# A change to a kernel

A Trainium2 kernel in Tile. Each change is traced through the code before it is run; then its result is given, and at the end why.

## The inputs

From the reference program:

~~~python
D_MODEL = 1024
BATCH = 1
SEQ = 1024
DEPTH = 1
CHUNK = 64
SUB = 16
N_SUB = CHUNK // SUB
EPS = 1e-6
A_HEADS = 8
A_DK = 128
A_KEY = A_HEADS * A_DK
A_DV = D_MODEL // A_HEADS
B_HEADS = 4
B_KEY = D_MODEL // 2
B_DK = B_KEY // B_HEADS
B_DV = D_MODEL // B_HEADS
B_RANK = 16
B_GATE_NORM = 16.0
C_HEADS = 8
C_DK = 128
C_KEY = C_HEADS * C_DK
C_DV = D_MODEL // C_HEADS
C_CONV = 4
C_QKV = 2 * C_KEY + D_MODEL
D_FF = 4 * D_MODEL
N_BRANCH = 3
SPLITS = (A_KEY, A_KEY, D_MODEL, D_MODEL,
          B_KEY, B_KEY, D_MODEL, B_RANK, D_MODEL,
          C_QKV, C_HEADS, C_HEADS, D_MODEL,
          N_BRANCH * D_MODEL)
N_IN = 2 * A_KEY + 2 * D_MODEL + 2 * B_KEY + 2 * D_MODEL + B_RANK + C_QKV + 2 * C_HEADS + D_MODEL + N_BRANCH * D_MODEL
_first_inputs = first_inputs
_narrow_inputs = first_inputs
D_MIX = D_MODEL
HEAD_DIM = 64
A_WIDTH = 3 * D_MIX // 8
A_HEADS_2 = A_WIDTH // HEAD_DIM
A_BLOCK = 128
B_WIDTH = 3 * D_MIX // 8
B_HEADS_2 = B_WIDTH // HEAD_DIM
def setup_inputs(seed=0):
    out = dict(first_inputs(seed))
    for name, value in second_inputs(seed + 1).items():
        if name != "x":
            out[name + "_2"] = value
    return out
def setup_inputs(seed=0):
    import zlib
    import numpy as np
    out = dict(_drawn_inputs(seed))
    spreads = {}
    factors = {'norm_mix_g_2': 8.0,
     'a_v_norm_g_2': 8.0,
     'a_spatial_w_2': 2.679,
     'a_spatial_b_2': 8.0,
     'b_conv_b_2': 8.0,
     'b_rg_w_2': 8.0,
     'b_rg_b_2': 64.0,
     'b_ig_w_2': 7.202,
     'b_ig_b_2': 64.0,
     'b_lambda_2': 4.785,
     'c_a_re_2': 64.0,
     'c_a_im_2': 39.048,
     'c_log_dt_2': 6.667,
     'c_b_re_2': 58.112,
     'c_b_im_2': 59.992,
     'c_c_re_2': 57.696,
     'c_c_im_2': 60.248,
     'c_glu_w_2': 7.092,
     'c_glu_b_2': 8.0,
     'mix_out_norm_g_2': 8.0,
     'norm_ffn_g_2': 8.0,
     'router_group_w_2': 4.708,
     'router_group_b_2': 8.0,
     'router_expert_w_2': 5.799,
     'router_expert_b_2': 64.0,
     'expert_w_gate_2': 4.708,
     'expert_w_up_2': 4.353,
     'expert_w_down_2': 4.366,
     'final_norm_g_2': 8.364}
    for name, (base, spread) in spreads.items():
        noise = np.random.default_rng([zlib.crc32(name.encode()), seed]).standard_normal(out[name].shape)
        drawn = base * np.exp(spread * noise) if base else spread * noise
        out[name] = jnp.asarray(drawn.astype(out[name].dtype))
    for name, factor in factors.items():
        out[name] = (out[name] * factor).astype(out[name].dtype)
    return out
~~~

## The kernel

This version passes the check below. Parts that the changes do not touch are left out, as marked.

~~~python
import math
from contextlib import ExitStack
import concourse.bass as bass
import concourse.tile as tile
from concourse import mybir
from concourse._compat import with_exitstack
import concourse._compat as _compat
def _quiet(msg, *args, **kwargs):
    pass
_compat.warn_once_per_call_stack = _quiet
_compat.log.warn_once_per_call_stack = _quiet
F32 = mybir.dt.float32
F32R = mybir.dt.float32r
I32 = mybir.dt.int32
U32 = mybir.dt.uint32
AF = mybir.ActivationFunctionType
OP = mybir.AluOpType
AX = mybir.AxisListType
PSUM = bass.MemoryType.PSUM
DRAM = bass.MemoryType.DRAM
POOL = mybir.EngineType.Pool
PE = mybir.EngineType.PE
T = 1024
D = 1024
NT = 8
EPS = 1e-6
PASSES = ((0, 0), (0, 1), (1, 0))
ORDER = [4 * g + j for j in range(4) for g in range(4)]
def bcast_rows(ap, n, parts=128):
    return bass.AP(tensor=ap.tensor, offset=ap.offset, ap=[[0, parts], [1, n]])
class Kern:
    PRI, PRC = 4000, 8000
    AHEAD = 6
# ... lines 34 to 43 stand in the diff
        s.cst = ctx.enter_context(tc.tile_pool(name="cst", bufs=1))
        s.dr = ctx.enter_context(tc.tile_pool(name="dr", bufs=1, space=DRAM))
        s.pp = ctx.enter_context(tc.tile_pool(name="pp", bufs=1, space=PSUM))
    def emit(s, name, ap, view=None):
        if name in s.dbg:
            d = s.dbg[name]
            s.nc.sync.dma_start(view(d) if view else d, ap)
    def htile(s, name):
        return s.hp.tile([128, 2, 8, 512], F32R, name=name, tag="hT", bufs=2)
    def pool(s, name, side=None):
        return s.tc.tile_pool(name=name, bufs=1, side=side, reuse_waits="tile")
    def mm(s, out, a, b, start=True, stop=True, **kw):
        n, m = math.prod(b.shape[1:]), math.prod(a.shape[1:])
        s.clk += (max(n, 2 * m) if b.dtype == F32R else 4 * max(n, m)) / 2400.0
        return s.nc.tensor.matmul(out, a, b, start=start, stop=stop, **kw)
    def tr(s, out, a, ident):
        s.clk += 0.107
# ... lines 61 to 64 left out
        return s.pp.tile([128, 512], F32, name="pl", tag="pl", bufs=2)
# ... lines 66 to 69 left out
    def consts(s):
        nc, cst = s.nc, s.cst
        with s.pool("cw") as w:
            fi = w.tile([128, 128], I32, name="fi")
            nc.gpsimd.iota(fi, pattern=[[1, 128]], base=0, channel_multiplier=0)
            pi = w.tile([128, 128], I32, name="pi")
            nc.gpsimd.iota(pi, pattern=[[0, 128]], base=0, channel_multiplier=1)
            xo = w.tile([128, 128], I32, name="xo")
# ... lines 78 to 80 left out
            df = w.tile([128, 128], I32, name="df")
            nc.gpsimd.iota(df, pattern=[[1, 128]], base=0, channel_multiplier=-1)
# ... lines 83 to 85 left out
            nc.vector.tensor_scalar(s.ident, dff, 0.0, None, op0=OP.is_equal)
# ... lines 87 to 113 left out
    def piece(s, parts, k, at=None):
        raw = s.wp.tile([128, 512], F32, name="wr", tag="wr", bufs=2)
        off = 0
        for ap in parts:
            n = ap.shape[2]
# ... lines 119 to 137 left out
    def run(s, gen):
        for _ in gen:
            pass
    def g_dense_ch(s, hT, W, evac, ths=(0, 1), ns=(0, 1)):
        acc = {}
        for kp in range(4):
            for n in ns:
                for th in ths:
# ... lines 146 to 148 left out
                    for k in range(2):
                        for i, (a, b) in enumerate(PASSES):
# ... lines 151 to 158 left out
    def g_dense_tok(s, hT, W, evac, tps=range(4)):
        acc = {}
        for kp in range(4):
            for tp in tps:
# ... lines 163 to 165 left out
                for j in range(2):
                    t = 2 * tp + j
                    for k in range(2):
                        for i, (a, b) in enumerate(PASSES):
# ... lines 170 to 184 left out
        for th in range(2):
# ... lines 186 to 189 left out
    def drive(s, blocks, queues):
        cur, state = None, [None] * len(queues)
        while True:
            best, moved = None, False
            for n, q in enumerate(queues):
# ... lines 195 to 215 left out
            if cur is None:
                for i, (ok, fn) in enumerate(blocks[:s.AHEAD]):
# ... lines 218 to 241 left out
    def phase0(s, hT):
        nc, A = s.nc, s.A
        g = s.wk.tile([128, D], F32, name="gain0", tag="Gc", bufs=1)
        nc.scalar.dma_start(g, bcast_rows(A["ln_mix_pre"], D))
        x = A["x"][0].rearrange("(t p) d -> t p d", p=128)
        def norm(t):
            xt = (s.wc, s.wk)[t % 2].tile([128, D], F32, name="xt", tag=("wc", "ia")[t % 2], bufs=3)
            nc.sync.dma_start(xt, x[t])
            h = s.wc.tile([128, D], F32, name="h0", tag="ic", bufs=4)
            r = s.wk.tile([128, 1], F32, name="r0", tag="css", bufs=3)
            nc.scalar.activation(h, xt, AF.Square, accum_out=r)
            s.rsqrt(r, r, 1.0 / D, EPS, 1)
# ... lines 254 to 261 left out
    OFF = dict(a_q=0, a_f=1024, a_i=2048, a_g=3072, b_q=4096, b_k=4608, b_v=5120, b_gk=6144,
               b_g=6160, c_q=7184, c_k=8208, c_v=9232, c_a=10256, c_b=10264, c_g=10272,
               m=11296)
    def phase1(s):
# ... lines 266 to 268 left out
        yT_d = s.dr.tile([D, T], F32, name="yT_d")
        with ExitStack() as es:
            hT = [s.htile("hT") for _ in range(2)]
# ... lines 272 to 284 left out
    def units(s, hT, w_in, yT_d):
        O = s.OFF
        free = s.free = dict(ic=4, ia=3, G=2, Gc=1, V=1)
# ... lines 288 to 290 left out
        on = s.on
# ... lines 292 to 304 left out
        P0 = dict(h=0, j=0, hh=0)
        V0 = s.wk.tile([128, 2, 2, 512], F32R, name="V0", tag="V", bufs=1)
        blocks = []
        def first():
            free["ic"] -= 2
            free["ia"] -= 3
            P = P0
            W1 = s.wcols(w_in, (O["c_q"], 128), (O["c_k"], 128),
                         at=(V0[:, 0], V0[:, 1], (s.wk, "wa", 2), (s.wk, "wa", 2)))
            W2 = s.wcols(w_in, (O["a_q"], 128), (O["a_f"], 128), at=(None, None, None, (s.wk, "G", 2)))
            outs, ev1 = s.conv_block((0, 8))
            qkf, ev2 = s.branch_a(0)
            n = 0
            for W, ev in ((W1, ev1), (W2, ev2)):
                for _ in s.g_dense_ch(hT, W, ev, ths=(0,)):
                    n += 1
                    if n % 8 == 6:
                        next(s.x)
                    yield
            QC.append(s.small1(hT, w_in, QB))
            yield from s.g_dense_ch(hT, W1, ev1, ths=(1,))
            P["q"], P["k"] = outs
            QC.append(s.chain_c(P, flush))
            yield from s.g_dense_ch(hT, W2, ev2, ths=(1,))
            QA.append(s.gla(qkf, ("A", 0), 0, 0, 128, 0, 0.5, True, flush))
        blocks.append((None, first))
        for j in range(4):
            for hh in range(2):
                h = 2 * j + hh
                P = dict(h=h, j=j, hh=hh) if h else P0
# ... lines 335 to 348 left out
                def aqf(h=h, j=j, hh=hh):
                    free["ia"] -= 3
# ... lines 351 to 363 left out
                if h:
                    blocks.append((ready("ia", 3), aqf))
# ... lines 366 to 368 left out
            def bqk(j=j):
                free["ia"] -= 3
                qkf = yield from s.branch_b(hT, w_in, j)
                QA.append(s.gla(qkf, ("B", j), j, 0, 256, 0, 128.0 ** -0.5, False, flush))
            blocks.append((lambda: free["ia"] >= 3 and "fB" in flag, bqk))
# ... lines 374 to 379 left out
    def params1(s):
        nc, A, cst = s.nc, s.A, s.c1
        wk = s.wk
        rows = s.wc.tile([108, 128], F32, name="prow", tag="oc", bufs=1)
        for r, n, v in ((0, 8, A["hgrn_lb_logits"][0].rearrange("(h p) -> h p", p=128)),
                        (8, 4, A["gla_b_gk"][0].rearrange("(h p) -> h p", p=128)),
                        (12, 96, A["gdn_conv"][0].rearrange("i (c p) -> (i c) p", p=128))):
            nc.scalar.dma_start(rows[r:r + n], v)
        pt = s.pst()
        nc.tensor.transpose(pt[:, :108], rows, s.ident[:108, :108])
# ... lines 390 to 408 left out
        s.on = {}
# ... lines 410 to 413 left out
    def small1(s, hT, w_in, QB):
# ... lines 415 to 423 left out
        sm = s.wk.tile([32, T], F32, name="sm", tag="G", bufs=2)
        for th in range(2):
            ps = s.psl()
            for k in range(8):
                for i, (a, b) in enumerate(PASSES):
# ... lines 429 to 477 left out
        s.rows = s.dr.tile([2, 64, 128], F32, name="rows")
# ... lines 479 to 484 left out
        for i in range(2):
            nc.scalar.dma_start(s.rows[i], rw[:, i * 128:(i + 1) * 128])
        QB.append(s.decay_b())
        yield 4.0
    def decay_b(s):
# ... lines 490 to 492 left out
        s.fB = s.dr.tile([4, 128, T], F32, name="fB")
        yield s.W_F0
        for h in range(4):
            f = s.wc.tile([128, T], F32, name="fb", tag="raw", bufs=s.B_RAW)
# ... lines 497 to 528 left out
    def finish(s, y, po, cs, dv, G, gc, rho, osc, first):
# ... lines 530 to 534 left out
        nc.vector.tensor_reduce(ss[:, :n], sq[:, :n * dv].rearrange("p (c d) -> p c d", c=n),
                                axis=AX.X, op=OP.add)
# ... lines 537 to 546 left out
        tmp = None if first else wk.tile([128, 512], F32, name="oy", tag="tmp2", bufs=2)
        for i, c in enumerate(cs):
            dst = y[:, c, gc:gc + dv] if first else tmp[:, i * dv:(i + 1) * dv]
# ... lines 550 to 553 left out
        if not first:
            yv = y[:, cs[0]:cs[0] + n, gc:gc + dv]
            nc.gpsimd.tensor_add(yv, yv, tmp[:, :n * dv].rearrange("p (c d) -> p c d", c=n))
    def gla(s, qkf, key, j, vc, dv, gc, osc, first, flush):
        nc, wk, flag, free = s.nc, s.wk, s.flag, s.free
# ... lines 559 to 561 left out
        def dots(a, b):
            p = wk.tile([128, 512], F32, name="qk", tag="te", bufs=s.B_TE)
            pv = p.rearrange("p (a b) -> p a b", b=a.shape[2]) if len(a.shape) == 3 else p
# ... lines 565 to 583 left out
        while h <= 64:
# ... lines 585 to 614 left out
            nb = T // (2 * h)
# ... lines 616 to 644 left out
        V = s.V
# ... lines 646 to 648 left out
        for c in range(8):
# ... lines 650 to 666 left out
            if c % n == n - 1:
                s.finish(s.yacc[j], po, list(range(c - n + 1, c + 1)), dv, G, gc, None, osc, first)
# ... lines 669 to 671 left out
        free["ia"] += 3
# ... lines 673 to 679 left out
        V = wk.tile([128, 8, 256], F32, name="V", tag="V", bufs=1)
# ... lines 681 to 683 left out
    def branch_a(s, h):
        nc, wk = s.nc, s.wk
        q = wk.tile([128, T], F32, name="aq", tag="ia", bufs=3)
        k = wk.tile([128, T], F32, name="ak", tag="ia", bufs=3)
        f = wk.tile([128, T], F32, name="af", tag="ia", bufs=3)
# ... lines 689 to 700 left out
    def branch_b(s, hT, w_in, j):
        nc, wk, O = s.nc, s.wk, s.OFF
        W = s.wcols(w_in, (O["b_q"] + j * 128, 128), (O["b_k"] + j * 128, 128))
        q = wk.tile([128, T], F32, name="bq", tag="ia", bufs=3)
        k = wk.tile([128, T], F32, name="bk", tag="ia", bufs=3)
        f = wk.tile([128, T], F32, name="bf", tag="ia", bufs=3)
# ... lines 707 to 711 left out
    def flush_y(s, j, yT_d):
# ... lines 713 to 716 left out
        for n in range(2):
            for g in range(2):
# ... lines 719 to 729 left out
                o = wk.tile([128, 512], F32, name="yo", tag="te", bufs=s.B_TE)
# ... lines 731 to 735 left out
    def conv_silu(s, R, ci, role):
        nc, wk = s.nc, s.wk
        acc = s.wc.tile([128, T], F32, name=f"cv_{role}", tag="ic", bufs=4)
        nc.scalar.activation(acc, R, AF.Copy, scale=s.cw[:, 3, ci:ci + 1])
        for i in range(1, 4):
            nc.vector.scalar_tensor_tensor(acc[:, i:], R[:, :T - i], s.cw[:, 3 - i, ci:ci + 1],
                                           acc[:, i:], op0=OP.mult, op1=OP.add)
        for th in range(2):
# ... lines 744 to 748 left out
    def conv_block(s, cis):
# ... lines 750 to 752 left out
        def ev(n, th, ps):
            if th == 0:
                R[n] = s.wc.tile([128, T], F32, name="raw", tag="raw", bufs=s.B_RAW)
# ... lines 756 to 759 left out
    def tok_ss(s, src, keep, ss):
        nc, wk = s.nc, s.wk
        for g in range(2):
# ... lines 763 to 769 left out
            nc.vector.tensor_reduce(ss[:, 4 * g:4 * g + 4], sq.rearrange("p (c d) -> p c d", c=4),
                                    axis=AX.X, op=OP.add)
            yield s.W_T + (0.5 if keep is not None else 0.0)
    def prep_c(s, P):
# ... lines 774 to 779 left out
        nc.scalar.dma_start(br.rearrange("p c i -> p (c i)"), bcast_rows(s.rows[0, h * 8], T))
        be = s.wc.tile([128, 8, 128], F32, name="be", tag="be", bufs=1)
        nc.scalar.dma_start(be.rearrange("p c i -> p (c i)"), bcast_rows(s.rows[1, h * 8], T))
# ... lines 783 to 801 left out
        kT = s.wc.tile([128, T], F32, name="kT", tag="wc", bufs=3)
# ... lines 803 to 836 left out
    def base_inverse(s):
# ... lines 838 to 841 left out
        X = s.wc.tile([128, 8, 32], F32, name="Xt", bufs=1)
# ... lines 843 to 846 left out
        nc.gpsimd.tensor_scalar(X, pr, -1.0, None, op0=OP.mult)
        for i in range(1, 32):
            nc.vector.tensor_mul(pr[:, :, :i], X[:, :, :i],
                                 nb[:, None, :i, i].to_broadcast([128, 8, i]))
            nc.vector.tensor_reduce(X[:, :, i], pr[:, :, :i + 1], axis=AX.X, op=OP.add, negate=True)
        for g in range(4):
            nc.scalar.dma_start(s.yb_d[:, g * 256:(g + 1) * 256],
                                X[32 * g:32 * g + 32].rearrange("p c j -> p (c j)"))
    def inverse(s, P):
# ... lines 856 to 860 left out
        X = s.wc.tile([128, 8, 128], F32, name="X", tag="br", bufs=1)
# ... lines 862 to 864 left out
        for g in range(2):
# ... lines 866 to 868 left out
            nc.scalar.copy(X[:, 4 * g:4 * g + 4], pt.rearrange("p (c d) -> p c d", c=4))
            yield s.W_T
        Tm = s.wc.tile([128, 8, 64], F32, name="Tm", tag="oc", bufs=1)
        for a in (0, 64):
# ... lines 873 to 875 left out
            for c in range(8):
                s.mm(ps[xb, c * 32:(c + 1) * 32], N[xa, c, xb], X[xa, c, xa],
# ... lines 878 to 888 left out
            if a == 0:
# ... lines 890 to 894 left out
                nc.scalar.mul(X[xb, :, xa], pv[xb], -1.0)
# ... lines 896 to 898 left out
        for c in range(8):
            s.mm(ps[up, c * 64:(c + 1) * 64], N[lo, c, up], X[lo, c, lo],
# ... lines 901 to 973 left out
    def gain(s, pool, name):
        g = pool.tile([128, D], F32, name="gain", tag="gain", bufs=2)
        s.nc.scalar.dma_start(g, bcast_rows(s.A[name], D))
        return g
    def residual(s, pool, row, x_src, x_dst, gpost, gnext, hT, t, hr=2):
        nc = s.nc
        xt = pool.tile([128, D], F32, name="xr", tag="xr", bufs=2)
        nc.sync.dma_start(xt, x_src.rearrange("(t p) d -> t p d", p=128)[t])
        h = pool.tile([128, D], F32, name="hr", tag="hr", bufs=hr)
# ... lines 983 to 985 left out
        s.rsqrt(st[:, 1:2], st[:, 0:1], 1.0 / D, EPS, 1)
# ... lines 987 to 989 left out
        s.rsqrt(st[:, 3:4], st[:, 2:3], 1.0 / D, EPS, 1)
        nc.vector.scalar_tensor_tensor(h, xt, st[:, 3:4], gnext, op0=OP.mult, op1=OP.mult)
        s.to_T(h, hT[t // 4], t % 4)
    def phase2(s, yT_d, x1_d):
# ... lines 994 to 997 left out
        with s.pool("pw", "right") as pw, s.pool("p2") as pl:
# ... lines 999 to 1011 left out
            for t in range(8):
                o1 = pl.tile([128, D], F32, name="o1", tag="o1", bufs=3)
                ps = [s.psd(), s.psd()]
                for k in range(8):
                    for nh in range(2):
                        for i, (a, b) in enumerate(PASSES):
# ... lines 1018 to 1026 left out
    def phase3(s, hT, x1_d, x2_d):
# ... lines 1028 to 1031 left out
        with s.pool("p3", "right") as pl, s.pool("p3a") as pa:
            ups = {}
            def expand(fb, at=(None,) * 4):
                U = ups[fb] = {}
                def ev(n, th, ps):
                    if th == 0:
                        U[n] = pl.tile([128, 2, T], F32R, name="uT", tag="uT", bufs=s.LATE * 2)
# ... lines 1039 to 1060 left out
            def rows(fb, nh, at=None):
# ... lines 1062 to 1066 left out
            acc = pa.tile([128, 8, D], F32, name="acc")
            for fb in range(16 - s.LATE):
                if fb > 1:
                    s.dense_ch(hT, *expand(fb))
                for nh in range(2):
                    P = rows(fb, nh)
# ... lines 1073 to 1080 left out
            with s.pool("p3b") as pb:
                gp = s.gain(pb, "ln_mlp_post")
                gn = s.gain(pb, "norm_mix_g_2")
                P = [[rows(fb, nh, (pb, "wd", 4 * s.LATE - 2) if nh == 0 or fb < 15 else None)
# ... lines 1085 to 1100 left out
    def s5_tables(s, pl):
        nc, A, cst = s.nc, s.A, s.cst
        V = nc.vector
        src = pl.tile([8, 3, 2, 64], F32, name="s5src")
        for i, n in enumerate(("c_a_re_2", "c_a_im_2")):
# ... lines 1106 to 1115 left out
        are, aim, dt = k[:, 0], k[:, 1], k[:, 2]
        ex, th, sn, sh, em, c1, den, fr, fi, t, t2 = (k[:, i] for i in range(3, 14))
        nc.scalar.activation(dt, dt, AF.Exp)
        V.tensor_mul(ex, are, dt)
        V.tensor_mul(th, aim, dt)
        V.tensor_scalar(t, th, 0.15915494309189535, None, op0=OP.mult)
        V.tensor_scalar(t, t, 12582912.0, None, op0=OP.add)
        V.tensor_scalar(t, t, 12582912.0, None, op0=OP.subtract)
# ... lines 1124 to 1127 left out
        nc.scalar.activation(sh, th, AF.Sin, scale=0.5)
        nc.scalar.activation(em, ex, AF.Tanh, scale=0.5)
        nc.scalar.activation(t, ex, AF.Exp)
        V.scalar_tensor_tensor(em, t, 1.0, em, op0=OP.add, op1=OP.mult)
# ... lines 1132 to 1135 left out
        P = pl.tile([128, 2, 9, 8], F32, name="s5P")
        re1, im1 = k[:, 14], k[:, 15]
        V.scalar_tensor_tensor(re1, c1, 1.0, em, op0=OP.add, op1=OP.mult)
        V.tensor_add(re1, re1, c1)
        V.scalar_tensor_tensor(im1, em, 1.0, sn, op0=OP.add, op1=OP.mult)
# ... lines 1141 to 1144 left out
        V.tensor_mul(den, are, are)
# ... lines 1146 to 1148 left out
        V.tensor_mul(fr, re1, are)
# ... lines 1150 to 1152 left out
        V.tensor_mul(fi, im1, are)
# ... lines 1154 to 1162 left out
        B = pl.tile([128, 4, 8, 16], F32, name="s5B")
        for i, n in enumerate(("c_b_re_2", "c_b_im_2")):
# ... lines 1165 to 1171 left out
        for i, n in enumerate(("c_c_re_2", "c_c_im_2")):
# ... lines 1173 to 1249 left out
    def phase4(s, hT, x2_d, x3_d, hn_d, next_pools):
        nc, tc, A = s.nc, s.tc, s.A
        pl = s.p4
        w = A["w_in_2"][0]
        GELU = AF.Gelu_apprx_tanh
        def t4(name):
            return pl.tile([128, T], F32, name=name, tag="q4", bufs=17)
# ... lines 1257 to 1264 left out
        first = [e9("w9", F32R).rearrange("p a b c -> p (a b c)")[:, :2048]
                 .rearrange("p (n a c) -> p n a c", n=2, a=2) for _ in range(3)]
        first = [(f[:, 0], f[:, 1]) for f in first]
# ... lines 1268 to 1294 left out
        for i, n in enumerate(("b_rg_w_2", "b_ig_w_2")):
# ... lines 1296 to 1298 left out
        cx = [t4("cx") for _ in range(2)]
        C = (s.wcols(w, (1536, 256), at=(None, None, None, first[0][0])),
# ... lines 1301 to 1315 left out
        s.dense_halves(hT, [C, (s.wcols(w, (768, 256), at=first[1] + first[2]), ev_b(0))])
# ... lines 1317 to 1345 left out
        for e in range(2):
            src = A["a_spatial_b_2"][0]
            nc.scalar.dma_start(bs[e * 64:(e + 1) * 64],
                                bass.AP(tensor=src.tensor, offset=src.offset + e * 128,
# ... lines 1350 to 1354 left out
        vt = [t4("vt").rearrange("p (b d) -> p b d", b=8) for _ in range(3)]
# ... lines 1356 to 1383 left out
        s.project(t4, e9, yA, yB, yC, x2_d, x3_d, hn_d, next_pools)
    def rglru(s, pl, t4, x, m, cw, cb, rgb, igb, m4, gw):
# ... lines 1386 to 1389 left out
        for i in range(1, 4):
            nc.vector.scalar_tensor_tensor(xc[:, i:], x[:, :T - i], cw[:, 3 - i, c1], xc[:, i:],
                                           op0=OP.mult, op1=OP.add)
        a, b = t4("lra"), t4("lrb")
        for th in range(2):
# ... lines 1395 to 1412 left out
    def s5_front(s, pl, t4, e, cx):
        nc = s.nc
        V = nc.vector
# ... lines 1416 to 1421 left out
        X = e("s5X").rearrange("p a q n -> p (a q n)")[:, :2048].rearrange("p (g n) -> p g n", g=16)
        src = cxp_d.rearrange("g (q c) s n -> s c (g q) n", c=16)
        for st in range(8):
            nc.scalar.dma_start(X[(7 - st) * 16:(8 - st) * 16], src[st])
# ... lines 1426 to 1432 left out
        for i in range(2):
            for g4 in range(2):
                ps = s.psl()
                for qi in range(4):
                    q = g4 * 4 + qi
                    for g in range(2):
                        nc.tensor.matmul(ps[g * 64:(g + 1) * 64, qi * 128:(qi + 1) * 128],
                                         wt[:, i, q, g * 64:(g + 1) * 64], X[:, g * 8 + q],
# ... lines 1441 to 1453 left out
        V.tensor_tensor_scan(U[0], Rf, a, 0.0, op0=OP.mult, op1=OP.add)
        V.tensor_tensor_scan(U[1], Rf, b, 0.0, op0=OP.mult, op1=OP.add)
# ... lines 1456 to 1466 left out
        def back(dcol, glb):
# ... lines 1468 to 1474 left out
            y_d = s.dr.tile([8, 16, 16, 128], F32, name="s5y_d")
            for g4 in range(4):
                ps = s.psl()
                for gi in range(4):
# ... lines 1479 to 1482 left out
                    nc.tensor.matmul(o, Tt[:, g], X[:, g], start=(gi == 0), stop=False,
# ... lines 1484 to 1487 left out
                yo = pl.tile([128, 4, 128], F32, name="s5yo", tag="q2", bufs=3)
                nc.scalar.copy(yo, ps.rearrange("p (g n) -> p g n", g=4))
                nc.scalar.dma_start(y_d.rearrange("s c g n -> (s c) g n")[:, g4 * 4:g4 * 4 + 4], yo)
# ... lines 1491 to 1493 left out
            for g in range(2):
                yc = t4("s5yc")
                ycv = yc.rearrange("p (s n) -> p s n", s=8)
                for q in range(8):
                    nc.scalar.dma_start(ycv[q * 16:(q + 1) * 16],
                                        y_d.rearrange("s c g n -> g c s n")[g * 8 + q])
# ... lines 1500 to 1523 left out
    def project(s, t4, e9, yA, yB, yC, x2_d, x3_d, hn_d, next_pools):
        nc, tc, A, pl = s.nc, s.tc, s.A, s.p4
        V = nc.vector
# ... lines 1527 to 1542 left out
        V.tensor_reduce(fold, s.ident.rearrange("p (j c) -> p c j", j=4)[:, :20], axis=AX.X, op=OP.add)
        lg = s.mo.tile([128, 8, 20], F32, name="lg")
        rn = pl.tile([128, 8], F32, name="rn")
        yT = [s.htile("y2T") for _ in range(2)]
        xv = x2_d.rearrange("(t p) d -> t p d", p=128)
        o1 = []
        def normed(Y, k0, scale, mul):
            acc = t4("ysq")
            for i, y in enumerate(Y):
# ... lines 1552 to 1563 left out
            for k, y in enumerate(Y, k0):
# ... lines 1565 to 1576 left out
        def partial(ks, r):
            for cb in range(4):
                x = slice(cb * 256, (cb + 1) * 256)
                acc = [s.psd() for _ in range(4)]
                for kk in (ks[:2], ks[2:]):
# ... lines 1582 to 1584 left out
                    for t in range(8):
                        o = acc[t // 2][:, t % 2 * 256:(t % 2 + 1) * 256]
                        for n, k in enumerate(kk):
                            for i, (a, b) in enumerate(PASSES):
# ... lines 1589 to 1601 left out
        PA = [e9("pA", F32R).rearrange("p a b c -> p (a b c)")[:, :2048]
              .rearrange("p (n a c) -> p n a c", n=2, a=2) for _ in range(3)]
# ... lines 1604 to 1609 left out
        nc.scalar.dma_start(gn, bcast_rows(A["norm_ffn_g_2"], D))
        s.route_consts()
        H = {}
        def norm(t):
            with tc.high_priority(s.PRI):
# ... lines 1615 to 1619 left out
                s.rsqrt(rn[:, t:t + 1], ss, 1.0 / D, EPS, 1)
                V.scalar_tensor_tensor(h, x, rn[:, t:t + 1], gn, op0=OP.mult, op1=OP.mult)
                nc.sync.dma_start(hn_d.rearrange("(t p) d -> t p d", p=128)[t], h)
        def turn(t):
            with tc.high_priority(s.PRI):
                x, hT = o1[t], t4("hnT").rearrange("p (k t) -> p k t", k=8)
                for gg in range(2):
                    pt = s.psl()
                    for k in range(4):
                        nc.tensor.transpose(pt[:, k * 128:(k + 1) * 128],
                                            x[:, (4 * gg + k) * 128:(4 * gg + k + 1) * 128], s.ident)
                    nc.scalar.copy(hT[:, 4 * gg:4 * gg + 4], pt.rearrange("p (k t) -> p k t", k=4))
            H[t] = hT
# ... lines 1633 to 1648 left out
        def tl(name, *shape, dt=F32):
            n = math.prod(shape)
            if off[1] is None or off[0] + n > 1024:
                off[:] = 0, t4("rts")
            v = off[1][:, off[0]:off[0] + n]
            off[0] += n
            if dt != F32:
                v = v.bitcast(dt)
            if len(shape) > 1:
                k = dict(zip("abc", shape))
                v = v.rearrange("p (%s) -> p %s" % (" ".join(k), " ".join(k)), **k)
            return v
        early = s.route(lg, 0, s.ROUTE, tl)
        with tc.manual_schedule(engines={PE}):
            for t in range(10):
                if t < 8:
                    x = o1[t]
                    for nh in range(2):
                        ps = s.psd()
                        for k in range(3):
                            for i, (a, b) in enumerate(PASSES):
# ... lines 1670 to 1676 left out
                        if t - 2 in (s.ROUTE - 1, s.ROUTE + 1):
                            next(early)
                    norm(t)
                if 1 <= t <= 8:
                    turn(t - 1)
                if t >= 8:
                    logits(t - 2)
                    logits_sum(t - 2)
            s.run(early)
        next_pools()
        s.run(s.route(lg, s.ROUTE, 8, tl))
    def route_consts(s):
        nc, mo = s.nc, s.mo
        def iota(name, n, pattern, base, mul):
            t = mo.tile([128, n], F32, name=name)
            nc.gpsimd.iota(t, pattern=pattern, base=base, channel_multiplier=mul,
                           allow_small_or_imprecise_dtypes=True)
# ... lines 1694 to 1700 stand in the diff
    def route(s, lg, lo, hi, tl):
        nc, tc = s.nc, s.tc
        V = nc.vector
        n = hi - lo
        io = s.iof[:, None, :16]
        i4 = io[:, :, :4].to_broadcast([128, n, 4])
        scr = tl("rscr", n, 4)
        sc1 = tl("rsc1", n)
        def first_max(x, mx, oh):
            V.tensor_reduce(mx, x, axis=AX.X, op=OP.max)
            V.tensor_tensor(scr, x, mx[:, :, None].to_broadcast([128, n, 4]), op=OP.is_lt)
            V.scalar_tensor_tensor(scr, scr, 8.0, i4, op0=OP.mult, op1=OP.add)
            V.tensor_reduce(sc1, scr, axis=AX.X, op=OP.min)
            V.tensor_tensor(oh, i4, sc1[:, :, None].to_broadcast([128, n, 4]), op=OP.is_equal)
        gm, ohg = tl("gm", n), tl("ohg", n, 4)
        G = lg[:, lo:hi, 0:4]
        first_max(G, gm, ohg)
        ge = tl("gex", n, 4)
        V.tensor_sub(ge, G, gm[:, :, None].to_broadcast([128, n, 4]))
        nc.scalar.activation(ge, ge, AF.Exp)
        gw = tl("gw2", n)
        V.tensor_reduce(gw, ge, axis=AX.X, op=OP.add)
        V.reciprocal(gw, gw)
        pr = tl("rpr", n, 16)
# ... lines 1725 to 1727 left out
        es = tl("es", n, 4)
        V.tensor_reduce(es, pr.rearrange("p t (g e) -> p t e g", g=4), axis=AX.X, op=OP.add)
        m1, o1, m2, o2 = tl("m1", n), tl("o1h", n, 4), tl("m2", n), tl("o2h", n, 4)
# ... lines 1731 to 1733 left out
        OH = [tl("OH", n, 16) for _ in range(2)]
# ... lines 1735 to 1738 left out
        M = tl("M", n, 16)
        V.tensor_add(M, OH[0], OH[1])
        C = tl("C", n + 1, 16)
# ... lines 1742 to 1749 left out
        if hi == 8:
            nc.tensor.matmul(ps[:, 128:144], s.ones, C[:, n], start=True, stop=True,
                             skip_group_check=True)
            s.cnt = s.mo.tile([128, 16], I32, name="cnt")
            V.tensor_copy(s.cnt, ps[:, 128:144])
        else:
            V.tensor_copy(s.taken, C[:, n])
        rk = tl("rk2", n, 16)
        V.scalar_tensor_tensor(rk, io.to_broadcast([128, n, 16]), 1024.0,
                               ps[:, 0:16 * n].rearrange("p (t e) -> p t e", t=n), op0=OP.mult, op1=OP.add)
        dq = tl("dq", 2, n, dt=I32)
        df = tl("destf", 2, n)
        for i in range(2):
            V.tensor_mul(pr, OH[i], rk)
            V.tensor_reduce(df[:, i], pr, axis=AX.X, op=OP.add)
        V.tensor_copy(dq, df)
        di = tl("di", 2, 2 * n, dt=I32)
        dv = di.rearrange("p a (i t) -> p a i t", i=2)
        V.tensor_scalar(dv[:, 0], dq, 127, None, op0=OP.bitwise_and)
        V.tensor_scalar(dv[:, 1], dq, 7, None, op0=OP.logical_shift_right)
        dc = tl("dc", 2, 2 * n)
        V.tensor_copy(dc, di)
        yield
        if lo == 0:
            s.table = s.pst()
        tb = s.table[:, :128]
        for i in range(2):
            HP = tl("HP", n, 128)
            HQ = tl("HQ", n, 128)
            for t in range(n):
                o = i * n + t
                (nc.gpsimd if o % 2 else V).tensor_scalar(HP[:, t], s.iof, dc[:, 0, o:o + 1], None,
                                                          op0=OP.is_equal)
                V.tensor_scalar(HQ[:, t], s.iof, dc[:, 1, o:o + 1], s.tokf[:, i, lo + t:lo + t + 1],
                                op0=OP.is_equal, op1=OP.mult)
# ... lines 1785 to 1799 stand in the diff
        V.tensor_scalar(m1, p, 1.0, None, op0=OP.add)
        V.reciprocal(m1, m1)
        V.tensor_mul(s.gate[:, 0, lo:hi], m1, gw)
        V.tensor_mul(s.gate[:, 1, lo:hi], s.gate[:, 0, lo:hi], p)
    def load(s, n, after=None):
        A, P = s.A, s.parts
        rows = lambda name, e: A[name][0][e].rearrange("(k p) n -> p k n", p=128)
        while len(P) < min(n, 100):
            q, i = divmod(len(P), 6)
            late = len(P) % sum(s.B_RW) >= s.B_RW[0]
            k = 4 if q < 16 and i < 4 else 2
            t = s.rw[late].tile([128, k, 2048 // k], F32, name="part", tag="rw", bufs=s.B_RW[late])
            if q == 16:
                vs = [s.x3v[:, 2 * i:2 * i + 2]]
            elif i < 4:
                f, r = divmod(i, 2)
                vs = [rows(w, ORDER[q])[:, 4 * r:4 * r + 4, f * 256:(f + 1) * 256]
                      for w in ("expert_w_gate_2", "expert_w_up_2")]
            else:
                vs = [rows("expert_w_down_2", ORDER[q])[:, 2 * i - 8:2 * i - 6]]
            n1 = t.shape[2] // len(vs)
            for j, v in enumerate(vs):
                if after is not None:
                    s.nc.vector.tensor_copy(t[:, 0, j * n1:j * n1 + 1], after[:, 0:1])
                s.nc.sync.dma_start(t[:, :, j * n1:(j + 1) * n1], v)
            P.append(t)
    def weight(s, q, i):
        P = s.parts[6 * q:6 * q + 6]
        if i < 16:
# ... lines 1829 to 1848 stand in the diff
                    for k in range(4):
                        nc.tensor.transpose(pt[:, k * 128:(k + 1) * 128],
                                            x[:, (4 * g + k) * 128:(4 * g + k + 1) * 128], s.ident)
                    pv = pt.rearrange("p (k t) -> p k t", k=4)
                    hi = xT[:, 0, 4 * g:4 * g + 4]
                    nc.scalar.copy(hi, pv)
                    V.tensor_sub(xT[:, 1, 4 * g:4 * g + 4], pv, hi.bitcast(F32))
            def turn_half(x, xT):
                pt = s.psl()
                for k in range(8):
                    nc.tensor.transpose(pt[:, k * 64:(k + 1) * 64], x[:64, k * 128:(k + 1) * 128],
                                        s.ident[:64, :64])
                pv = pt.rearrange("p (k t) -> p k t", k=8)
                nc.scalar.copy(xT[:, :, :64], pv)
                V.tensor_sub(xT[:, :, 64:], pv, xT[:, :, :64].bitcast(F32))
            def cut(q, i):
                x, w = s.weight(q, i), ring[i % s.B_PC]
                nc.scalar.copy(w[:, 0], x)
                (nc.gpsimd if i in s.POOLCUT else V).tensor_sub(w[:, 1], x, w[:, 0].bitcast(F32))
            def body(q, specs, nxt, tail):
                alone = len(specs) == 1
                B = []
                for xT, b, half, prep in specs:
# ... lines 1872 to 1877 left out
                    B.append((xT, b, half, h, []))
                def bank(half, w):
                    return s.psd() if alone or not half else (s.pss, s.pst)[w]()
                def piece(i):
                    return ring[i % s.B_PC]
                def done(i):
                    i += s.B_PC
# ... lines 1885 to 1887 left out
                        cut(nxt, i - 24)
                def gate_up(blk, fh, k):
                    xT, _, half, _, P = blk
                    w = piece(8 * fh + k)
                    if len(P) == fh:
                        P.append(bank(half, fh))
                    if half:
                        for c in range(2):
                            nc.tensor.matmul(P[fh], xT[:, k], w[:, c], start=(k == 0 and c == 0),
                                             stop=(k == 7 and c == 1))
                    else:
                        for i, (a, c) in enumerate(PASSES):
                            nc.tensor.matmul(P[fh], xT[:, a, k], w[:, c], start=(k == 0 and i == 0),
                                             stop=(k == 7 and i == 2))
                def unit(blk, fh):
                    _, _, half, hT, P = blk
                    with tc.high_priority(s.PRI):
                        g, u = P[fh][:, :256], P[fh][:, 256:]
                        if half:
                            t = pl.tile([128, 512], F32, name="th", tag="th", bufs=1)
                            nc.scalar.copy(t[:, :256], g)
                            V.tensor_copy(t[:, 256:], u)
                        else:
                            t = pl.tile([128, 256], F32, name="et", tag="et", bufs=3)
                            nc.scalar.activation(t, g, AF.Tanh, scale=0.5)
                            V.scalar_tensor_tensor(t, t, 1.0, g, op0=OP.add, op1=OP.mult)
                            V.scalar_tensor_tensor(t, t, 0.5, u, op0=OP.mult, op1=OP.mult)
                    def turned():
                        n = t.shape[1] // 128
                        pt = s.psl()
                        pv = pt[:, :128 * n].rearrange("p (k t) -> p k t", k=n)
                        for k in range(n):
                            nc.tensor.transpose(pv[:, k], t[:, k * 128:(k + 1) * 128], s.ident)
                        if half:
                            z = pl.tile([128, 4, 64], F32, name="et", tag="et", bufs=3)
                            V.tensor_copy(z, pv[:, :, :64])
                            V.tensor_add(z, z, pv[:, :, 64:])
                            g, u = z[:, :2], z[:, 2:]
                            y = t[:, :128].rearrange("p (k t) -> p k t", k=2)
# ... lines 1927 to 1954 left out
                Q = [[] for _ in B]
                def down(j, k, nh):
                    _, _, half, hT, _ = B[j]
                    if len(Q[j]) == nh:
                        Q[j].append(bank(half, nh))
                    w = piece(16 + 2 * k + nh)
                    for i, (a, c) in enumerate(PASSES):
                        r = 2 * k + k // 2 + a
                        h = hT[:, r:r + 2].rearrange("p a t -> p (a t)") if half else hT[:, a, k]
                        nc.tensor.matmul(Q[j][nh], h, w[:, c], start=(k == 0 and i == 0),
                                         stop=(k == 3 and i == 2))
                for n, (k, nh) in enumerate(((0, 0), (1, 0), (0, 1), (1, 1), (2, 0), (2, 1), (3, 0), (3, 1))):
                    for j in range(len(B)):
                        down(j, k, nh)
                    done(16 + 2 * k + nh)
                    if n >= (s.T_B if alone else 1) and turns:
                        turns.pop(0)()
                for (_, b, half, _, _), p in zip(B, Q):
                    m = 64 if half else 128
                    yo = pl.tile([m, D], F32, name="yo", tag="yoh" if half else "yo2", bufs=1 if half else 2)
                    nc.scalar.copy(yo[:, :512], p[0][:m])
# ... lines 1976 to 2013 stand in the diff
                for q in range(16):
                    s.load(6 * q + sum(s.B_RW))
# ... lines 2016 to 2026 stand in the diff
                        with more.Else():
                            small()
                    def later(b, last):
                        xs = [gather(e, b + i, "yo2", 2) for i in range(2)]
                        body(q, [(XT, b, False, lambda: turn(xs[0], XT)),
                                 (XT1, b + 1, False, lambda: turn(xs[1], XT1))],
                             nxt if last else q, tail if last else nop)
                    def many():
                        body(q, [b0, b1], q, nop)
                        with tc.If(c > 512) as most:
                            for b in (2, 4, 6):
                                later(b, b == 6)
                        with most.Else():
                            later(2, True)
# ... lines 2041 to 2047 stand in the diff
                        lambda: pick(320, run(b0, b1, half(XT2, 2)), many)))
    def combine(s, y_d):
        nc, tc, A = s.nc, s.tc, s.A
        V = nc.vector
        with s.pool("p7") as pl:
            gf = pl.tile([128, D], F32, name="gf")
            nc.scalar.dma_start(gf, bcast_rows(A["final_norm_g_2"], D))
            ov = s.out.rearrange("(t p) d -> t p d", p=128)
            for t in range(8):
                x = s.parts[96 + t // 2][:, t % 2]
                ys = []
                for i in range(2):
                    y = pl.tile([128, D], F32, name=f"yg{i}", bufs=4)
                    nc.sync.dma_start(y, y_d[i * T + t * 128:i * T + t * 128 + 128])
                    ys.append(y)
                for i in range(2):
                    V.scalar_tensor_tensor(x, ys[i], s.gate[:, i, t:t + 1], x, op0=OP.mult, op1=OP.add)
                st = pl.tile([128, 2], F32, name="st7", bufs=4)
                nc.scalar.activation(ys[0], x, AF.Square, accum_out=st[:, 0:1])
                s.rsqrt(st[:, 1:2], st[:, 0:1], 1.0 / D, EPS, 1)
                if t in s.CPOOL:
                    nc.scalar.activation(x, x, AF.Copy, scale=st[:, 1:2])
                    nc.gpsimd.tensor_mul(x, x, gf)
                else:
                    V.scalar_tensor_tensor(x, x, st[:, 1:2], gf, op0=OP.mult, op1=OP.mult)
                nc.scalar.dma_start(ov[t], x)
    def main(s):
# ... lines 2075 to 2081 stand in the diff
            s.wp = ds.enter_context(s.pool("wp"))
            s.hp = ds.enter_context(s.pool("hp"))
            yT_d = s.phase1()
            s.second(ds, yT_d, x1_d, x2_d, x3_d, hn_d, y_d)
    def second(s, ds, yT_d, x1_d, x2_d, x3_d, hn_d, y_d):
        with ExitStack() as es:
            s.mo = es.enter_context(s.pool("mo", "right"))
            hT = s.phase2(yT_d, x1_d)
            hT = s.phase3(hT, x1_d, x2_d)
            s.parts, s.rw = [], []
            s.x3v = x3_d.rearrange("(t p) d -> p t d", p=128)
            def next_pools():
                ds.close()
                s.rw.append(es.enter_context(s.pool("rwa")))
                s.load(s.EARLY)
            with s.pool("p4e", "right") as s.p4e, s.pool("p4", "right") as s.p4:
                s.phase4(hT, x2_d, x3_d, hn_d, next_pools)
            s.rw.append(es.enter_context(s.pool("rwb")))
            s.moe(hn_d, y_d)
            s.combine(y_d)
# ... lines 2102 to 2111 left out
def kernel(**inputs):
# ... lines 2113 to 2117 left out
    for name in _INS:
        a = _np.ascontiguousarray(inputs[name])
        arrays[f"in_{name}_dram"] = a
        args[name] = nc.dram_tensor(f"in_{name}_dram", a.shape, mybir.dt.from_np(a.dtype),
                                    kind="ExternalInput").ap()
    out = nc.dram_tensor("out_0_dram", (1, T, D), F32, kind="ExternalOutput").ap()
# ... lines 2124 to 2128 left out
~~~

## The check

Each version is built for the chip and then run in the instruction-level simulator with its race detector on. The run must end, and the outputs must be finite and agree with the reference within bounds. A version can fail by a data race, a semaphore race, a deadlock, NaN or inf, wrong values, a read of memory that it has not written, or a refusal by the build. The simulator fills memory that was never written with NaN and refuses most reads of bytes that still belong to an earlier tile. Tile gives a tile its slot at its first write; tiles of one tag take their slots in the order in which the code first writes them, while other ready work may be reordered; a deadlock over slots is found when the kernel is built. The race detector takes semaphore waits and drains, with what follows from them, as order. Queue order serves between TensorE's matmuls and transposes, except in the row-tile case below; on another engine it does not order a compute instruction's write after an earlier compute instruction's read, whatever the distance. It also counts as data races, when nothing orders them, two engines on one PSUM bank and 32-partition quadrant, reads included; two matmuls from different row tiles of one tiling mode into one bank and quadrant; and two Pool instructions in which different Q7 cores both read or both write the same 16 partitions, the cores being counted from each operand's start partition. A wait on an engine's compute instruction covers its earlier compute instructions. Most reads of SBUF or PSUM bytes last written under another tensor's name are refused, padding included.

## Change 1, to the kernel above

~~~diff
--- before.py
+++ after.py
@@ -34,10 +34,9 @@
     W_Q0, W_LV, W_S, W_FI, W_T, W_H, W_BI = 3.0, 2.2, 1.0, 4.5, 1.3, 1.0, 40.0
     W_FL, W_PC, W_R, W_FB, W_F0, W_D = 12.0, 14.0, 1.0, 16.0, 20.0, 5.0
     B_RAW, B_TE, LATE, B_RW, ROUTE, EARLY = 2, 2, 2, (10, 4), 4, 6
-    NODEP, BC = 1, 1
     CPOOL = (0, 2, 4)
     T_A, T_B, LEAD = 10, 2, 4
-    POOLCUT, B_PC, B_X1 = (10, 13, 19, 22), 6, 2
+    POOLCUT, B_PC = (10, 13, 19, 22), 6
     def __init__(s, ctx, tc, A, out, dbg):
         s.ctx, s.tc, s.nc, s.A, s.out, s.dbg = ctx, tc, tc.nc, A, out, dbg or {}
         s.clk = 0.0
@@ -1694,7 +1693,6 @@
             return t
         s.iof = iota("iof", 128, [[1, 128]], 0, 0)
         s.tokf = iota("tokf", 16, [[1024, 2], [128, 8]], 1, 1).rearrange("p (i t) -> p i t", i=2)
-        s.dump = iota("dump", 1, [[1, 1]], 2 * T + 1, 1)
         s.taken = mo.tile([128, 16], F32, name="taken")
         nc.vector.memset(s.taken, 0.0)
         s.gate = mo.tile([128, 2, 8], F32, name="gate")
@@ -1785,15 +1783,8 @@
                 nc.tensor.matmul(tb, HP[:, t], HQ[:, t], start=(lo == 0 and i == 0 and t == 0),
                                  stop=(hi == 8 and i == 1 and t == n - 1), skip_group_check=True)
         if hi == 8:
-            ib = tl("ib", 128, dt=I32)
-            V.tensor_scalar(ib, tb, -1.0, None, op0=OP.add)
-            s.ia = s.mo.tile([128, 128], I32, name="ia")
-            V.tensor_single_scalar(s.ia, ib, 1023, op=OP.bitwise_and)
-            e0 = tl("e0", 128)
-            V.tensor_scalar(e0, tb, 0.0, s.dump, op0=OP.is_equal, op1=OP.mult)
-            V.scalar_tensor_tensor(e0, tb, -1.0, e0, op0=OP.add, op1=OP.add)
-            s.ir = s.mo.tile([128, 128], I32, name="ir")
-            V.tensor_copy(s.ir, e0)
+            s.slots = s.mo.tile([128, 128], I32, name="slots")
+            V.tensor_scalar(s.slots, tb, -1.0, None, op0=OP.add)
         p = tl("rp", n)
         V.tensor_sub(p, m2, m1)
         nc.scalar.activation(p, p, AF.Exp)
@@ -1829,20 +1820,24 @@
             return P[i // 4][:, i % 4]
         k, nh = divmod(i - 16, 2)
         return P[4 + k // 2][:, k % 2, nh * 512:(nh + 1) * 512]
-    def yargs(s):
-        return dict(bounds_check=2 * T - 1, oob_is_err=False) if s.BC else {}
     def moe(s, hn_d, y_d):
         nc, tc, A = s.nc, s.tc, s.A
         V = nc.vector
         with s.pool("me") as pl:
+            ifull = pl.tile([128, 128], I32, name="ifull", tag="et", bufs=3)
+            ia, ir = pl.tile([128, 128], I32, name="ia"), s.slots
+            for v, m in ((ifull, T - 1), (ia, 3 * T - 1), (ir, 4 * T - 1)):
+                V.tensor_single_scalar(v, s.slots, m, op=OP.bitwise_and)
+            def fetch(e, b, x, full=False):
+                n, o = x.shape[0], 8 * e + b
+                nc.gpsimd.indirect_dma_start(
+                    out=x, out_offset=None, in_=hn_d, in_offset=bass.IndirectOffsetOnAxis(
+                        ap=(ifull if full else ia)[:n, o:o + 1], axis=0),
+                    **({} if full else dict(bounds_check=T - 1, oob_is_err=False)))
             def gather(e, b, tag, bufs):
                 x = pl.tile([128, D], F32, name="xg", tag=tag, bufs=bufs)
-                fetch(e, b, x)
+                fetch(e, b, x, True)
                 return x
-            def fetch(e, b, x, n=128):
-                nc.gpsimd.indirect_dma_start(
-                    out=x[:n], out_offset=None, in_=hn_d,
-                    in_offset=bass.IndirectOffsetOnAxis(ap=s.ia[:n, 8 * e + b:8 * e + b + 1], axis=0))
             def turn(x, xT):
                 for g in range(2):
                     pt = s.psl()
@@ -1976,38 +1971,30 @@
                     V.tensor_copy(yo[:, 512:], p[1][:m])
                     o = ORDER[q] * 8 + b
                     d = nc.gpsimd.indirect_dma_start(
-                        out=y_d, out_offset=bass.IndirectOffsetOnAxis(ap=s.ir[:m, o:o + 1], axis=0),
-                        in_=yo, in_offset=None, **s.yargs())
-                    if s.NODEP:
-                        tc.add_to_no_dep_group("y", d.ins)
-                        tc.declare_no_dep(d.ins, group="y", reason="rows of y_d are disjoint")
+                        out=y_d, out_offset=bass.IndirectOffsetOnAxis(ap=ir[:m, o:o + 1], axis=0),
+                        in_=yo, in_offset=None, bounds_check=2 * T - 1, oob_is_err=False)
+                    tc.add_to_no_dep_group("y", d.ins)
+                    tc.declare_no_dep(d.ins, group="y", reason="rows of y_d are disjoint")
             cnt = {}
-            def first(q):
-                return gather(ORDER[q], 0, "xg0", 1)
-            def second(q):
+            X = [[pl.tile([128, D], F32, name="xg0")] for _ in range(1)] * 2
+            X = [X[0] + [pl.tile([64 * (3 - b), D], F32, name=f"xg{b}{i}") for b in (1, 2)]
+                 for i in range(2)]
+            def fetch_all(q):
                 e = ORDER[q]
-                c = cnt[q] = nc.values_load(s.cnt[0:1, e:e + 1], min_val=0, max_val=1024)
-                x = pl.tile([128, D], F32, name="xg", tag="xg1", bufs=s.B_X1)
-                x2 = pl.tile([64, D], F32, name="xg2", tag="xg2", bufs=s.B_X1)
-                with tc.If(c > 192) as full:
-                    fetch(e, 1, x)
-                    with tc.If(c > 256):
-                        fetch(e, 2, x2, 64)
-                with full.Else():
-                    with tc.If(c > 128):
-                        fetch(e, 1, x, 64)
-                return x, x2
+                for b, t in enumerate(X[q % 2]):
+                    fetch(e, b, t, q < 2)
+                cnt[q] = nc.values_load(s.cnt[0:1, e:e + 1], min_val=0, max_val=1024)
             XT = pl.tile([128, 2, 8, 128], F32R, name="xT0")
             XT1 = pl.tile([128, 2, 8, 128], F32R, name="xT1")
             XTH = XT1.rearrange("p a k t -> p (a k t)")[:, :1024].rearrange("p (k t) -> p k t", k=8)
             XT2 = pl.tile([128, 8, 128], F32R, name="xT2")
             ring = [pl.tile([128, 2, 512], F32R, name=f"pc{i}") for i in range(s.B_PC)]
             def ready(q):
-                turn(x[q][0], XT)
+                turn(X[q % 2][0], XT)
             nop = lambda: None
             with tc.manual_schedule(engines={POOL, PE}):
-                x = {0: [first(0), *second(0)]}
-                s.load(sum(s.B_RW), x[0][0])
+                fetch_all(0)
+                s.load(sum(s.B_RW), X[0][0])
                 ready(0)
                 for i in range(s.B_PC):
                     cut(0, i)
@@ -2016,11 +2003,11 @@
                     nxt = None if q == 15 else q + 1
                     tail = nop if q == 15 else (lambda: ready(q + 1))
                     if q < 15:
-                        x[q + 1] = [first(q + 1), *second(q + 1)]
+                        fetch_all(q + 1)
                     c = cnt[q]
                     e = ORDER[q]
                     b0 = (XT, 0, False, nop)
-                    b1 = (XT1, 1, False, lambda: turn(x[q][1], XT1))
+                    b1 = (XT1, 1, False, lambda: turn(X[q % 2][1], XT1))
                     def pick(n, small, big):
                         with tc.If(c > n) as more:
                             big()
@@ -2041,7 +2028,7 @@
                     def run(*specs):
                         return lambda: body(q, specs, nxt, tail)
                     def half(xT, i):
-                        return xT, i, True, lambda: turn_half(x[q][i], xT)
+                        return xT, i, True, lambda: turn_half(X[q % 2][i], xT)
                     pick(128, run(b0), lambda: pick(
                         256,
                         lambda: pick(192, run(b0, half(XTH, 1)), run(b0, b1)),
@@ -2075,7 +2062,7 @@
         nc, tc = s.nc, s.tc
         dt = lambda n, *sh: s.dr.tile(list(sh), F32, name=n)
         x1_d, x2_d, x3_d, hn_d = (dt(n, T, D) for n in ("x1_d", "x2_d", "x3_d", "hn_d"))
-        y_d = dt("y_d", 2 * T + 128, D)
+        y_d = dt("y_d", 2 * T, D)
         with ExitStack() as ds:
             s.c1 = ds.enter_context(s.pool("c1"))
             s.consts()
~~~

### Trace

1. The hunks, in order.
- Constants: `NODEP`, `BC`, `B_X1` go.
- `route_consts`: the `dump` iota goes.
- `route`, `hi == 8`: `ib`, `s.ia`, `e0`, `s.ir` go; `s.slots` ([128,128] I32, pool `mo`) = `tb` − 1, read from PSUM on VectorE.
- `moe` head: `ifull` (pool `me`, tag `et`, bufs=3), `ia` (pool `me`), `ir` = `s.slots`; three VectorE masks, the last in place; `fetch` gains a bounds-checked form; `gather` uses `ifull`.
- Scatter into `y_d`: index `ir`, bounds check 2T−1, the no-dep group now unconditional.
- `first`/`second` give way to `fetch_all` over persistent tiles: one shared `xg0`, and per parity a [128,D] and a [64,D] tile. The `tc.If` blocks around the fetches go.
- `ready`, `b1`, `half` read `X[q % 2]`.
- `y_d` shrinks to 2T rows.

2. Index values. `tokf` has base 1 and pattern `[[1024, 2], [128, 8]]` with channel multiplier 1, so a filled table entry is i·1024 + token + 1, range 1..2048, and an empty one is 0. `s.slots` is then 0..2047 or −1.
- `ifull` = & 1023: the token, or 1023 for empty. Always inside `hn_d`.
- `ia` = & 3071 (0xBFF, bit 10 cleared): 1500 → 476, 2047 → 1023, −1 → 3071, which is above `bounds_check=T - 1` and skipped.
- `ir` = & 4095: 0..2047 kept, −1 → 4095, above `2 * T - 1` and skipped. No write reaches past row 2047, so 2T rows of `y_d` suffice.

3. Order of the masks. The tuple puts `ir` last; VectorE reads `s.slots` twice, then rewrites it in place. These are tracked tile accesses outside any critical section, so Tile draws the write-after-read wait. Even the rewritten value gives the same two masks: 4095 & 1023 = 1023, 4095 & 3071 = 3071. All operands are I32 in SBUF, the same op form as the removed `s.ia` line.

4. Are skipped rows ever unwritten? The expression `[[...] for _ in range(1)] * 2` makes one `xg0`; the second line adds `xg10`, `xg20` and `xg11`, `xg21`, of 64·(3−1) = 128 and 64·(3−2) = 64 rows. `fetch(e, b, t, q < 2)` is full at q=0 (`xg0`, `xg10`, `xg20`) and q=1 (`xg0`, `xg11`, `xg21`). Every row is thus written under its own name before q=2. At q=7 or q=15, skipped rows hold earlier finite tokens; their results go to index 4095 and are dropped. In `gate_up` the tokens are the stationary columns, so each output row depends on its own token only. No NaN arises here.

5. Reuse of the persistent tiles. `fetch_all(q + 1)` overwrites `xg0`, last read by `ready(q)`, traced as the tail of trip q−1 (or before the loop for q=0). Its next reader is `ready(q + 1)`, the tail of trip q. At q=4, the fetch fills `X[1]` for expert 5, last read in trip 3, while trip 4 reads `X[0][1]` and `X[0][2]`. The parity separates them. The writes are now outside any `If`, and each is a tracked write after tracked transposes.

6. Space. Old: `xg0` 4 KiB, `xg1` 2×4, `xg2` 2×4 = 20 KiB. New: five tiles of 4 KiB per partition = 20 KiB. `ia` adds 512 B to `me`; `mo` loses 512 B and `dump`. `ifull` (512 B) sits in an `et` slot of 1 KiB. The growth is small.

7. How long does `ifull` hold its `et` slot? It is first written at the head of `moe`. Its readers are the full fetches at q=0 and q=1, and also `gather`, which always passes `True`. `gather` is called in `later`: `xs = [gather(e, b + i, "yo2", 2) for i in range(2)]`, reached from `many`, which is traced in every trip q=0..15 under `pick(320, ..., many)`. The last read is in trip 15's `If` blocks. So one of the three `et` slots is taken for the whole of `moe`, and two remain for all other `et` tiles. The passing code had three.

8. How many `et` tiles are live together? In `unit(blk, fh)` a full block writes `t` (tag `et`) at once, and its last printed reader is the transpose inside `turned()`, which is deferred: `turns.pop(0)()` appears in the down loop. A half block takes `th` (bufs=1) and, inside `turned()`, a `z` of tag `et`.
- `run(b0)`: one block, two values of `fh`, at most two `t`. Two slots are enough.
- `run(b0, b1)`: two full blocks × two `fh` = four `t` tiles per body.
- `run(b0, b1, half(XT2, 2))`: those four plus two `z`.

9. Where are the turns issued? In the down loop the order is (0,0), (1,0), (0,1), (1,1), then (2,0). With more than one block, a pop follows n ≥ 1, that is after n=1, 2, 3 before k=2 begins at n=4. `t` has 256 columns, two k-slices per `fh`, so k=0,1 need the `fh`=0 results and k=2,3 the `fh`=1 results. The `fh`=1 turns of up to three blocks can therefore all still be pending when the down loop starts. For two full blocks that means `t(b0,1)` and `t(b1,1)` live together. With `ifull` that fills all three slots.

10. Does a third request come while both are held? Two candidates follow from the printed lines.
- Three-block body: the half block's `turned()` writes `z` on VectorE. If pops run in block order, both `t` tiles are transposed first and the slot is free; in that order `z` does not block.
- The `fh`=0 tiles: `t(b0,1)` needs the slot of `t(b0,0)`, freed by its transposes. If those come in TensorE order before the down matmuls, as k=0 requires, and do not depend on `unit(·,1)`, the wait resolves.
The lines that queue the units and pop the `fh`=0 turns (1927 to 1954) are left out.

11. Does the smaller ring close a cycle? TensorE order is fixed by `tc.manual_schedule(engines={POOL, PE})`. A write of `t` waits on a transpose; a cycle needs that transpose to stand behind a matmul that waits on the blocked unit. In the two-block body `bank` gives four `psd` tiles for gate/up and four for down; a down bank may wait on `unit(·,1)` releasing its gate/up bank. By step 9 those units need only the slots of the `fh`=0 tiles, whose turns precede `down` at k=0. In the three-block body, `z` for `fh`=0 needs a slot: if `t(b0,1)` and `t(b1,1)` were both written earlier in code order, their turns sit after n=1, while `down(2, 0, 0)` at n=0 needs that `z`. That would be a cycle, but it requires the half's `fh`=0 turn to follow both `fh`=1 units. The single `th` buffer forces that turn before the half's own `fh`=1 unit, not before the other two. The printed lines do not show this order.

12. Removed waits. The `If` blocks of `second` went with their conditional writes; `values_load` of `s.cnt` remains per expert, after the fetches. The scatter's no-dep group was active before with `NODEP` = 1, and filled rows stay distinct by step 2.

13. Weighing. Values, bounds, initialisation and tile reuse close. No fault is certain from the printed lines. The possible one is a slot deadlock at build on tag `et`, now two free slots instead of three. The riskiest new access is the bounds-checked gather into persistent tiles, closed by `fetch(e, b, t, q < 2)`. The forecast is a pass, with the `et` deadlock as the main risk.

Verdict before the run: it passes the check (chance of passing: 57 in 100).

### Result

The version deadlocked.

~~~text
DeadlockException: Deadlock detected!
Tile et_28795 (needed by I-28712, BassTileConditionalBlock from kernel.py::2012) is waiting for a slot of tag 'et' (without tag= or offset=, a tile's tag is its name) of pool 'me' (bufs=3); only 1 of that tag's slots is held (by ifull_26754), but this control-flow block can't start until as many are free as its body uses.
If the tiles on a line above must be live at the same time, raise bufs= for their tag or give some of them another tag.
  line 2111, in kernel: with tile.TileContext(nc, schedule_with_timeline_sim=True) as tc:
~~~

## Trying a fix

Step 7 found it: `ifull_26754` is the held slot of tag `et` (bufs=3), kept by `gather` in every trip. The conditional block's body uses all three. `gather` needs an index of its own, so that `ifull` ends with the full fetches of q=0 and q=1.

~~~diff
--- before.py
+++ after.py
@@ -1837,5 +1837,9 @@
             def gather(e, b, tag, bufs):
                 x = pl.tile([128, D], F32, name="xg", tag=tag, bufs=bufs)
-                fetch(e, b, x, True)
+                ix = pl.tile([128, 1], I32, name="ix", bufs=2)
+                V.tensor_single_scalar(ix, ir[:, 8 * e + b:8 * e + b + 1], T - 1, op=OP.bitwise_and)
+                nc.gpsimd.indirect_dma_start(
+                    out=x, out_offset=None, in_=hn_d,
+                    in_offset=bass.IndirectOffsetOnAxis(ap=ix[:, 0:1], axis=0))
                 return x
             def turn(x, xT):
~~~

The last reader of `ifull` becomes `fetch_all(1)`, traced before trip 0's first `pick`, so all three `et` slots can be free for the block. The masked `ir` gives the same index: 4095 & 1023 = 1023. Two `ix` slots add little space, against 512 B for a separate `ifull`. The risks are a space total already too large, a wait between VectorE and the manually ordered Pool queue, or another fault behind the deadlock; a pass is likelier. Chance of passing: 77 in 100.

The patched version passed the check.

The run confirms that the build orders all of `moe` and that the outputs agree; the patched version was not run on a chip. The patch cures the fault: `ifull` keeps its `et` slot only up to `fetch_all(1)`, before trip 0's blocks. It gives up the precomputed index in `later`, where each gather now waits for a VectorE mask. The fault shows at no other printed place. The forecast's doubt about space did not come true.

## Why change 1 failed

The deciding rule comes from the message: this control-flow block cannot start until as many slots of tag `et` are free as its body uses. The message gives one slot as held and three in all, so the body uses more than the two that were free. How the build counts the body's use is not printed. It is not the number of tiles allocated, since the patched body allocates more than three `et` tiles and passes with three slots.

The reader that decides is `gather`, in the `many` branch: it reads `ifull` in every trip, so `ifull` still holds its slot when the waiting block is to start, and that block's body uses more than the two that are free.

In the earlier passing kernel the gathers read `s.ia` of pool `mo`, and every printed `et` tile was allocated inside the blocks, so that all three slots were free at entry.

On a chip. The build stops while the instructions are being ordered, so no program exists and nothing reaches a chip.

The trace in hindsight. Step 7 found the cause: "one of the three `et` slots is taken for the whole of `moe`". Steps 8 to 11 then asked the wrong question: "How many `et` tiles are live together?" They took it that the conditional could start with two slots free and that its tiles would then take them in turn as in straight-line code, and searched for a cycle in TensorE order.

No step looked at the entry of `with tc.If(c > n) as more:`. That line is printed, and with its `Else` it encloses the calls of `body`. A tag shared between a tile held across the block and four or more tiles inside it was visible, though the exact entry rule is taken here from the message.

"Two slots are enough" in step 8 is beside the point, since `run(b0)` is only one branch of the outermost conditional. The cycle through `z` in step 11 is not what the message reports, and the patched version passes with `z` still on `et` and the same three slots. Step 13 ranked the risk below a pass. The index ranges in steps 2 and 4 hold.

To carry over. When a change puts a long-lived tile on a tag whose other tiles are allocated inside a `tc.If` whose body does not use that tile, compare `bufs` minus the slots held across the block with the slots that the block's body uses. The comparison is made at the block's entry, so a tile that is held across the block cannot give its slot back in time.
